# Two-layer hybrid model: differential attention, latent attention, state-space scan, neighbourhood attention, feed-forward

A Trainium2 kernel in Tile, and a series of changes to it. Each change is traced through the code, then its result is given.

The residual `x` for 512 grid tokens and 256 context tokens stays in SBUF while `run` passes it through feed-forward blocks and two mixers. Most projections hold their operands as F32R high and low parts, and `mm3` issues three TensorE matmuls for each product into PSUM tiles from `ps` and `pb`, which VectorE and ScalarE evacuate, mostly into the rotating `u` tiles. Each mixer is a list of generators that `pipeline` advances in stages, while a second generator, the filler, issues projection matmuls between the stages at a rate set by `share`; `fill_until` runs the filler until a needed result exists. In `mixer_cd`, `na_v` writes values to the DRAM tile `vspill`, `na_load` reads them back as key blocks, and `na_unit` forms scores, adds the `rpb` bias, exponentiates and multiplies by the values. Tile derives the semaphores from the order in which the code reads and writes each tile.

## The inputs

The reference program's inputs, by name, type and shape:

~~~text
x: float32 [1, 512, 1024]
c: float32 [1, 1024]
ctx: float32 [1, 256, 1024]
c_ctx: float32 [1024]
w_mod: float32 [2, 1024, 9216]
b_mod: float32 [2, 9216]
g_ffn1: float32 [2, 1024]
w_ffn1_in: float32 [2, 1024, 5632]
w_ffn1_out: float32 [2, 2816, 1024]
g_mix: float32 [2, 1024]
g_ffn2: float32 [2, 1024]
w_ffn2_in: float32 [2, 1024, 5632]
w_ffn2_out: float32 [2, 2816, 1024]
ab_w_in: float32 [1, 1024, 1984]
ab_lam_q1: float32 [1, 64]
ab_lam_k1: float32 [1, 64]
ab_lam_q2: float32 [1, 64]
ab_lam_k2: float32 [1, 64]
ab_g_subln: float32 [1, 128]
ab_g_q: float32 [1, 256]
ab_w_uq: float32 [1, 256, 768]
ab_g_kv: float32 [1, 128]
ab_w_ukv: float32 [1, 128, 1024]
ab_w_out: float32 [1, 1024, 1024]
cd_w_in: float32 [1, 1024, 4640]
cd_conv_w: float32 [1, 5, 2048]
cd_conv_b: float32 [1, 2048]
cd_dt_bias: float32 [1, 2, 16]
cd_a_log: float32 [1, 2, 16]
cd_d_skip: float32 [1, 2, 16]
cd_g_norm: float32 [1, 1024]
cd_rpb: float32 [1, 8, 15, 31]
cd_w_out: float32 [1, 1536, 1024]
g_final: float32 [1024]
~~~

## The kernel

This version passes the check below. Parts that the changes do not touch are left out, as marked.

~~~python
import math
from contextlib import ExitStack, nullcontext
import numpy as np
import concourse.bass as bass
import concourse.tile as tile
from concourse import mybir
F32 = mybir.dt.float32
F32R = mybir.dt.float32r
BF16 = mybir.dt.bfloat16
AF = mybir.ActivationFunctionType
ALU = mybir.AluOpType
AX = mybir.AxisListType
P = 128
D = 1024
KD = D // P
NX = 512
NC = 256
T = NX + NC
FF = 2816
NFT = FF // P
EPS = 1e-6
GRID_W = 64
SLOT = 774
NU = 39
STREAMS = ((0, 0, NX), (1, NX, NC))
FINE = ((0, 0, 256), (0, 256, 256), (1, NX, NC))
def fine(streams):
    return FINE if len(streams) == 2 else FINE[:2]
class Acc:
    def __init__(self, parts):
        self.parts = parts
    def at(self, m, c0, n):
        for (p0, ap) in self.parts:
            if p0 <= c0 and c0 + n <= p0 + ap.shape[-1]:
                return ap[:m, c0 - p0:c0 - p0 + n]
        raise AssertionError
# ... lines 37 to 43 left out
MLA_SCALE = 192.0 ** -0.5
LAMBDA_INIT = 0.8 - 0.6 * math.exp(0.0)
ROT = [(i + 16) % 32 for i in range(32)]
CONST_COLS = 128 + 256 + 2 + 2
class Hybrid:
    def __init__(self, es, tc, a):
        self.tc, self.nc, self.a = tc, tc.nc, a
        pool = lambda n, b, **k: es.enter_context(tc.tile_pool(name=n, bufs=b, **k))
# ... lines 52 to 65 left out
    def u(self, n=T, dt=F32, name="u"):
        t = self.pu.tile([P, SLOT], dt, tag="u", name=name)
        return t[:, :n]
    def sm(self, n, name, bufs=None, dt=F32):
        k = {} if bufs is None else {"bufs": bufs}
        return self.psm.tile([P, n], dt, tag=f"sm_{name}", name=name, **k)
    def ps(self, name="ps"):
        return self.pps.tile([P, 1024], F32, tag="ps", name=name)
    def pb(self, name="pb"):
        return self.ppb.tile([P, 512], F32, tag="pb", name=name)
    def wraw(self, src):
        n = src.shape[-1]
        r = self.pwr.tile([P, 1024], F32, tag="wr", name="wraw")[:, :n]
# ... lines 79 to 85 left out
    def wload(self, src, pool=False):
# ... lines 87 to 89 left out
        H = self.pwh.tile([P, 1024], F32R, tag="wH", name="wH")[:, :n]
        L = self.pwh.tile([P, 1024], F32R, tag="wL", name="wL")[:, :n]
# ... lines 92 to 94 left out
    def wfeed(self, srcs):
        self.wsrcs.extend(srcs)
    def wahead(self, n):
        while len(self.wq) < n and self.wsrcs:
            self.wq.append(self.wload(self.wsrcs.pop(0)))
    def wtake(self, n):
        self.wahead(n)
        out, self.wq = self.wq[:n], self.wq[n:]
        return out
    def mm3(self, out, l, r, start, stop):
        mm = self.nc.tensor.matmul
        mm(out, l[0], r[0], start=start, stop=False)
        mm(out, l[0], r[1], start=False, stop=False)
        mm(out, l[1], r[0], start=False, stop=stop)
    def acc2(self, name):
        return Acc([(0, self.ps(name))])
    def acc2b(self, name):
        return Acc([(0, self.pb(name)), (NX, self.pb(name))])
    def accs(self, n, name):
        return [self.acc2(name) if i < 2 else self.acc2b(name) for i in range(n)]
# ... lines 115 to 122 left out
    def proj(self, blocks, streams, rhs, nk, ks=None):
        for (s, c0, n) in streams:
            for k in ks or range(nk):
                for acc, (WH, WL), w0, wk, m in blocks:
                    lo = w0 + wk * k
                    self.mm3(acc.at(m, c0, n), (WH[:, lo:lo + m], WL[:, lo:lo + m]),
                             (rhs[0][k][:, c0:c0 + n], rhs[1][k][:, c0:c0 + n]), k == 0, k == nk - 1)
    def split(self, src, H, L, pool=False):
        nc = self.nc
        nc.scalar.copy(H, src)
        (nc.gpsimd if pool else nc.vector).tensor_tensor(L, src, H.bitcast(F32), ALU.subtract)
    def stacked(self, f, n, key, name):
        nc = self.nc
        S = [self.u(n, F32R, name + "S") for _ in range(2)]
        L = self.u(n, F32R, name + "L")
# ... lines 138 to 143 left out
    def score2(self, outs, q, k, qs, chunks):
        mm = self.nc.tensor.matmul
        for c0, ks in chunks:
# ... lines 147 to 149 left out
            for e, out in outs:
                r = slice(64 * e, 64 * e + 64)
                mm(out[:, c0:c0 + n], q[0][e][r, qs], k[1][r, ks], start=False, stop=True)
    def evac_split(self, src, H, L, scale=None):
        nc = self.nc
        if scale is None:
# ... lines 156 to 166 left out
    def spawn(self, gen):
        if next(gen, self) is not self:
            self.active.append(gen)
    def step(self):
        stages = list(reversed(self.active))
        for g in stages:
            if next(g, self) is self:
                self.active.remove(g)
            self.fill_some(self.share / len(stages))
    def pipeline(self, items):
        for it in items:
            if callable(it):
# ... lines 179 to 185 left out
    def fill_until(self, cond):
        while not cond():
            self.credit -= next(self.filler, 0.0)
# ... lines 189 to 201 left out
    def load(self):
        nc, a = self.nc, self.a
        c = self.pc
        self.cst = c.tile([P, CONST_COLS], F32, name="cst")
# ... lines 206 to 210 left out
        self.x = c.tile([P, KD, T], F32, name="x")
        self.bmod = c.tile([P, 2, 9, KD], F32, name="bmod")
        nc.scalar.dma_start(self.bmod, a["bmod"])
        self.gcol = c.tile([P, 7, KD], F32, name="gcol")
        nc.scalar.dma_start(self.gcol, a["gcol"])
        self.neghalf = c.tile([P, 8], F32, name="neghalf")
        nc.gpsimd.memset(self.neghalf, -0.5)
        self.mod = [c.tile([P, 9, KD, 2], F32, name=f"mod{l}") for l in range(2)]
        self.gsc = c.tile([P, 6, KD, 2], F32, name="gsc")
        self.half = c.tile([P, 4, KD, 2], F32, name="half")
    def load_small(self):
        nc, a, c = self.nc, self.a, self.pc
        self.absmall = c.tile([P, 8], F32, name="absmall")
        nc.scalar.dma_start(self.absmall, a["absmall"])
        self.convw = c.tile([P, 16, 6], F32, name="convw")
        nc.scalar.dma_start(self.convw, a["convw"])
        self.rows = c.tile([P, 3, 32], F32, name="rows")
        nc.scalar.dma_start(self.rows, a["cdrows"].unsqueeze(0).to_broadcast((P, 3, 32)))
    def load_x(self):
        for k in range(KD):
            self.nc.sync.dma_start(self.x[:, k], self.a["xT"][:, k])
    def silu_c(self):
# ... lines 233 to 235 left out
        self.sc = self.pc.tile([P, KD, 32], F32, name="sc")
# ... lines 237 to 279 left out
    def half_scale(self, l, which):
        i = l * 2 + which
        ns = 1 if l == 1 and which == 1 else 2
        self.nc.vector.tensor_scalar(self.half[:, i, :, :ns], self.mod[l][:, 2 + 6 * which, :, :ns], 0.5, None, ALU.mult)
# ... lines 284 to 321 left out
    def spread(self, r, n):
        bc = self.pb("bc") if n <= 512 else self.ps("bc")
        for t in range(n // P):
            self.nc.tensor.transpose(bc[:, t * P:(t + 1) * P], r[:, t:t + 1].to_broadcast([P, P]), self.ident)
        return bc[:, :n]
    def norm_begin(self, apart):
        self.acc = self.u(T, name="acc")
        self.sql = self.u(T, name="sql") if apart else None
# ... lines 330 to 340 left out
    def norm_next(self, l, which, streams):
        self.nrm = (l, which, fine(streams))
        self.hH = self.hL = None
        self.stats = {}
    def norm_stat(self, ci):
        s, c0, n = self.nrm[2][ci]
        self.stats[ci] = self.rstd((self.acc,) if self.sql is None else (self.acc, self.sql), c0, n, D, EPS)
    def norm_apply(self, ci):
# ... lines 349 to 363 left out
        def scaled(k):
            ts[k] = self.u(n, name="nt")
            nc.vector.scalar_tensor_tensor(ts[k], self.x[:, k, c0:c0 + n], self.gsc[:, gidx, k, s:s + 1], bc, ALU.mult, ALU.mult)
        for k in range(2):
            scaled(k)
        for k in range(KD):
            t, shift = ts.pop(k), self.mod[l][:, shift_j, k, s:s + 1]
            H, L = self.hH[k][:, c0:c0 + n], self.hL[k][:, c0:c0 + n]
# ... lines 372 to 388 left out
    def norm_first(self):
# ... lines 390 to 400 left out
        def ready():
# ... lines 402 to 405 left out
            for k in range(KD):
# ... lines 407 to 415 left out
                for (s, c0, n) in STREAMS:
                    H = self.hH[k][:, c0:c0 + n]
# ... lines 418 to 421 left out
    def resid(self, acc, d, ch, scal, norm):
        s, c0, n = ch
        xs = self.x[:, d, c0:c0 + n]
        self.nc.vector.scalar_tensor_tensor(xs, acc.at(P, c0, n), scal[:, d, s:s + 1], xs, ALU.mult, ALU.add)
        if norm and n == 256 and d >= KD - 3:
            self.norm_add(d, c0, n)
# ... lines 428 to 459 left out
    def ffn_feed(self, l, which):
        win, wout = self.a[f"win{l}{which}"], self.a[f"wout{l}{which}"]
        f0 = 0
        for nf in (8, 7, 7):
            self.wfeed([win[2 * f0 + j] for j in range(2 * nf)])
            self.wfeed([wout[d][:, f0 * P:(f0 + nf) * P] for d in range(KD)])
            f0 += nf
    def ffn(self, l, which, streams, rate, norm, feed, ready=None):
# ... lines 468 to 471 left out
        for gi, nf in enumerate((8, 7, 7)):
# ... lines 473 to 476 left out
            while i < len(order):
# ... lines 478 to 498 left out
                for acc, (f, half) in zip(accs, take):
# ... lines 500 to 503 left out
                    else:
# ... lines 505 to 507 left out
                        H, L = self.u(n, F32R, "gH"), self.u(n, F32R, "gL")
# ... lines 509 to 515 left out
            f0 += nf
    def rope(self, acc, dst, scale):
        nc = self.nc
        for (c0, n, ap) in acc.pieces(T):
# ... lines 520 to 524 left out
        nc.vector.tensor_tensor(dst[:, :NX], dst[:, :NX], rot, ALU.add)
    def rope_split(self, src, scale, name, put):
        f = self.u(T, name="ropef")
        self.rope(src, f, scale)
        yield
        put(self.stacked(f, T, name == "k", name))
    def softmax_parts(self, ps, cols):
        nc = self.nc
        nm = self.sm(1, "nm")
# ... lines 534 to 539 left out
        return p, r, s
    def transposes(self, src, n, out):
        for t in range(n):
            self.nc.tensor.transpose(out[:, t * P:(t + 1) * P], src[:, t * P:(t + 1) * P], self.ident)
# ... lines 544 to 551 left out
    def key_chunks(self, qt):
        return ((0, NX), (NX, NC)) if qt < 4 else ((NX, NC),)
    def mixer_ab(self):
# ... lines 555 to 572 left out
        nlam = self.pc.tile([P, 1], F32, name="nlam")
# ... lines 574 to 581 left out
        def head_block(hd, which, acc=None):
            put = lambda v: qk.__setitem__((hd, which), v)
            acc = block(2 * hd + which) if acc is None else acc
            yield from self.rope_split(acc, 1.0 if which else 0.125, "qk"[which], put)
        cat = [None] * 8
        nc.vector.tensor_scalar(small[:, 4:5], small[:, 0:1], 1.0 - LAMBDA_INIT, None, ALU.mult)
        def to_cat(o, gcol, idx):
            H, L = self.u(T, F32R, "catH"), self.u(T, F32R, "catL")
# ... lines 590 to 602 left out
        def pv(at, kts, v, hd):
            po = self.pb("po")
            for i, kt in enumerate(kts):
                nc.tensor.matmul(po[:, :P], at[:, i * P:(i + 1) * P], v[hd][:, kt],
                                 start=i == 0, stop=i == len(kts) - 1)
            return po[:, :P]
        ods, sss = {}, {}
        def diff(hd, qt):
            if qt == 0:
                ods[hd] = self.u(T, name="od")
                sss[hd] = self.sm(8, "dss", 2)
            o, ss = ods[hd], sss[hd]
            q, k = qk[(hd, 0)], qk[(hd, 1)]
            kts = range(6) if qt < 4 else range(4, 6)
            n = len(kts)
            off = kts[0] * P
            qs = slice(qt * P, (qt + 1) * P)
            pr = []
            for c in range(2):
                sc = self.ps("sc")
                self.score2([(c, sc)], q, k, qs, [(c0 - off, slice(c0, c0 + w)) for c0, w in self.key_chunks(qt)])
                pr.append(self.softmax_parts(sc, n * P))
            (p0, r0, s0), (p1, r1, _) = pr
            rho = self.sm(1, "rho")
            nc.vector.scalar_tensor_tensor(rho, s0, nlam, r1, ALU.mult, ALU.mult)
            nc.vector.scalar_tensor_tensor(p0, p1, rho, p0, ALU.mult, ALU.add)
            yield
            at = turned(p0, n)
            yield
            po = pv(at, kts, vd, hd)
            nc.vector.tensor_scalar(o[:, qs], po, r0, None, ALU.mult)
            nc.scalar.activation(po, o[:, qs], AF.Square, accum_out=ss[:, qt:qt + 1])
            if qt == 5:
                yield
                v = self.sm(8, "v")[:, :6]
                nc.vector.tensor_scalar(v, ss[:, :6], 1.0 / P, EPS, ALU.mult, ALU.add)
                r = self.sm(8, "r")[:, :6]
                nc.gpsimd.tensor_tensor(r, v, self.neghalf[:, :6], ALU.pow)
                o3 = o.rearrange("p (t e) -> p t e", e=P)
                nc.vector.tensor_tensor(o3, o3, r.unsqueeze(2).to_broadcast([P, 6, P]), ALU.mult)
                yield
                to_cat(o, small[:, 4:5], hd)
        lat = {}
        def mla(hd, qt):
            if qt == 0:
                ods[4 + hd] = self.u(T, name="om")
            o = ods[4 + hd]
            rows = slice(64 * (hd % 2), 64 * (hd % 2) + 64)
            qn, kn, qr, kr = lat["qn"][hd], lat["kn"][hd], lat["qr"][hd // 2], lat["kr"]
            kts = range(6) if qt < 4 else range(4, 6)
            n = len(kts)
            off = kts[0] * P
            qs = slice(qt * P, (qt + 1) * P)
            sc = self.ps("sc")
            for (c0, w) in self.key_chunks(qt):
                out = sc[:, c0 - off:c0 - off + w]
                self.mm3(out, (qn[0][:, qs], qn[1][:, qs]), (kn[0][:, c0:c0 + w], kn[1][:, c0:c0 + w]), True, False)
                qe = qr[0][hd % 2]
                nc.tensor.matmul(out, qe[:, qs], kr[0][:, c0:c0 + w], start=False, stop=False)
                nc.tensor.matmul(out, qe[rows, qs], kr[1][rows, c0:c0 + w], start=False, stop=True)
            p, r, _ = self.softmax_parts(sc, n * P)
            yield
# ... lines 665 to 668 left out
            if qt == 5:
                yield
                to_cat(o, None, 4 + hd)
        half_w = lambda half: lambda d: a["wabo"][d][:, half * 512:(half + 1) * 512]
        half_rhs = lambda half: ([c[0] for c in cat[4 * half:4 * half + 4]], [c[1] for c in cat[4 * half:4 * half + 4]])
        self.wfeed([a["wabqk"][3]] + [a["wabv"][i] for i in range(4)] + [a["wabqk"][i] for i in range(4, 12)]
                   + [a["wuq"][0], a["wukv"], a["wuq"][1]])
        accs = self.accs(3, "pq")
        self.head([(acc, w, 0, P, P) for acc, w in zip(accs, self.wtake(3))])
        items = [head_block(i // 2, i % 2, acc) for i, acc in enumerate(accs)] + [head_block(1, 1)]
        vd = [self.u(T, name="vh").rearrange("p (t e) -> p t e", e=P) for _ in range(4)]
        def values():
            vp = [self.ps("vp") for _ in range(2)]
            vb = [vp[0][:, 0:512], vp[0][:, 512:1024], vp[1][:, 0:512], vp[1][:, 512:1024], self.pb("vp"), self.pb("vp")]
            for kp in range(4):
                w = self.wtake(1)[0]
                self.wahead(1)
                for kk in range(2):
                    k = 2 * kp + kk
                    for t in range(6):
                        self.mm3(vb[t],
                                 (h[0][k][:, t * P:(t + 1) * P], h[1][k][:, t * P:(t + 1) * P]),
                                 (w[0][:, kk * 512:(kk + 1) * 512], w[1][:, kk * 512:(kk + 1) * 512]),
                                 k == 0, k == KD - 1)
            for t in range(6):
                self.head_values(vb[t], t, vd)
            yield
        items.append(values())
        items.append(lambda: self.start_fill(self.ab_fill(h, qk, small, lat)))
        for hd in range(4):
            items.append(lambda s=(2.5, 3.0, 3.0, 4.0)[hd]: self.set_share(s))
            items.append(lambda hd=hd: self.fill_until(lambda: (hd, 1) in qk))
            for qt in range(6):
                items.append(diff(hd, qt))
        items.append(lambda: self.set_share(0.8))
        for hd in range(4):
            items.append(lambda hd=hd: self.fill_until(lambda: len(lat.get("kn", ())) > hd))
            for qt in range(6):
                items.append(mla(hd, qt))
        items.append(lambda: self.fill_some(1000.0))
        self.pipeline(items)
        self.wfeed([half_w(i)(d) for i in range(2) for d in range(KD)])
        self.ffn_feed(0, 1)
        self.out_proj(4, half_rhs(0), STREAMS, self.mod[0][:, 5], None)
        self.out_proj(4, half_rhs(1), STREAMS, self.mod[0][:, 5], (0, 2, STREAMS))
    def start_fill(self, gen):
        self.filler, self.credit = gen, 0.0
    def set_share(self, s):
        self.share = s
    def quanta(self, blocks, streams, rhs, nk, quantum):
        done = 0.0
        for (_, c0, n) in streams:
            for k in range(nk):
                for acc, (WH, WL), w0, wk, m in blocks:
                    lo = w0 + wk * k
                    self.mm3(acc.at(m, c0, n), (WH[:, lo:lo + m], WL[:, lo:lo + m]),
                             (rhs[0][k][:, c0:c0 + n], rhs[1][k][:, c0:c0 + n]), k == 0, k == nk - 1)
                    done += 3 * n / 2400.0
                if done >= quantum:
                    yield done
                    done = 0.0
        if done:
            yield done
    def pieces(self, w, w0, wk, nk, rhs, quantum, evac):
        for (_, c0, n) in STREAMS:
            acc = self.pb("pf")
            done = 0.0
            for k in range(nk):
# ... lines 737 to 739 left out
                done += 3 * n / 2400.0
                if done >= quantum and k < nk - 1:
                    yield done
                    done = 0.0
            evac(c0, n, acc[:, :n])
            yield done
    def rope_x(self, dst):
        nc = self.nc
        rot = self.u(NX, name="rot")
        nc.vector.stream_shuffle(rot, dst[:, :NX], mask=ROT)
        nc.vector.tensor_tensor(rot, rot, self.rsin, ALU.mult)
        nc.vector.tensor_tensor(dst[:, :NX], dst[:, :NX], self.rcos, ALU.mult)
        nc.vector.tensor_tensor(dst[:, :NX], dst[:, :NX], rot, ALU.add)
    def ab_fill(self, h, qk, small, lat):
        nc = self.nc
        def take():
            w = self.wtake(1)[0]
            self.wahead(1)
            return w
        def projected(w, w0, nk, rhs, scale, rope, put, name):
            f = self.u(T, name="pf")
            def evac(c0, n, ap):
                nc.scalar.activation(f[:, c0:c0 + n], ap, AF.Copy, scale=scale)
                if rope and c0 == 0:
                    self.rope_x(f)
            yield from self.pieces(w, w0, P, nk, rhs, 1.2, evac)
            if name is None:
                put(f)
                return
            if name == "kr":
                H, L = self.u(T, F32R, name + "H"), self.u(T, F32R, name + "L")
                self.split(f, H, L)
                put((H, L))
            else:
                put(self.stacked(f, T, name == "k", name))
        for hd in (2, 3):
            for wh in range(2):
                yield from projected(take(), 0, KD, h, 1.0 if wh else 0.125, True,
                                     lambda v, key=(hd, wh): qk.__setitem__(key, v), "qk"[wh])
        raw = []
        for i in range(2):
            yield from projected(take(), 0, KD, h, 1.0, False, raw.append, None)
        def squares(fs):
            acc = self.u(T, name="lacc")
# ... lines 784 to 789 left out
        def scaled(r, fs, gs):
            for (_, c0, n) in STREAMS:
                bc = self.spread(r[:, c0 // P:(c0 + n) // P], n)
                for f, g in zip(fs, gs):
                    nc.vector.scalar_tensor_tensor(f[:, c0:c0 + n], f[:, c0:c0 + n], g, bc, ALU.mult, ALU.mult)
        def parts(fs, key):
            lat[key] = ([], [])
            for f in fs:
                H, L = self.u(T, F32R, "latH"), self.u(T, F32R, "latL")
                self.split(f, H, L)
                lat[key][0].append(H)
                lat[key][1].append(L)
        acc = squares(raw[:2])
        yield from projected(take(), 0, KD, h, 1.0, False, raw.append, None)
        rq = self.rstd((acc,), 0, T, 256, EPS)
        acc = squares(raw[2:])
        kr = projected(take(), 0, KD, h, 1.0, True, lambda v: lat.__setitem__("kr", v), "kr")
        for i in range(2):
            yield next(kr)
# ... lines 809 to 816 left out
        parts(raw[2:], "ckv")
        def evac_to(H, L, scale):
            return lambda c0, n, ap: self.evac_split(ap, H[:, c0:c0 + n], L[:, c0:c0 + n], scale)
        lat.update(qn=[], kn=[], qr=[], v=[self.u(T, name="vh").rearrange("p (t e) -> p t e", e=P) for _ in range(4)])
# ... lines 821 to 827 left out
        def query(b):
            H, L = self.u(T, F32R, "qnH"), self.u(T, F32R, "qnL")
            yield from self.pieces(wq, b * 256, P, 2, lat["cq"], 1.2, evac_to(H, L, MLA_SCALE))
            lat["qn"].append((H, L))
        for hd in range(4):
# ... lines 833 to 837 left out
            H, L = self.u(T, F32R, "knH"), self.u(T, F32R, "knL")
            yield from self.pieces(wkv, hd * P, P, 1, ckv, 1.2, evac_to(H, L, None))
            lat["kn"].append((H, L))
    def mixer_cd(self):
# ... lines 842 to 845 left out
        dsum = self.pc.tile([P, 16], F32, name="dsum")
        nc.vector.tensor_tensor(dsum, rows[:, 2, 0:16], rows[:, 2, 16:32], ALU.add)
        yspill = self.pd.tile([KD, P, NX], F32, name="yspill")
        vspill = self.pd.tile([T, 512], F32, name="vspill")
        csd = self.pd.tile([4, 2, 16, P], F32, name="csd")
# ... lines 851 to 868 left out
        def tcol(t):
            return t * P if t < 4 else 514 + (t - 4) * P
# ... lines 871 to 878 left out
        grp = [{"x": [None, None]} for _ in range(4)]
        def take():
            w = self.wtake(1)[0]
            self.wahead(1)
            return w
# ... lines 884 to 894 left out
        def xbc(g, kind):
            p = self.acc2("pxbc")
            yield from self.quanta([(p, take(), 0, P, P)], STREAMS[:1] if kind == "c" else STREAMS, h, KD, 1.2)
            self.spawn(xbc_done(g, kind, p))
        def xbc_first(kinds):
            accs = self.accs(3, "pxbc")
            self.head([(acc, w, 0, P, P) for acc, w in zip(accs, self.wtake(3))])
            return [xbc_done(0, kind, acc) for kind, acc in zip(kinds, accs)]
# ... lines 903 to 922 left out
        tt = self.pc.tile([P, 192], F32, name="dtv")
        dtt = self.pc.tile([P, 192], F32, name="dtt")
        cs = self.pc.tile([P, 2, 6, 16], F32, name="cs")
        ecs = self.pc.tile([P, 2, 6, 16], F32, name="ecs")
        etot = self.pc.tile([P, 2, 6, 16], F32, name="etot")
        wst = self.pc.tile([P, 2, 6, 16], F32, name="wst")
        ldt = self.pc.tile([P, 192], F32, name="ldt")
        ldd = ldt.rearrange("p (t d c) -> p d t c", d=2, c=16)
        dtd = dtt.rearrange("p (t d c) -> p d t c", d=2, c=16)
        def dt_proj():
            p = self.acc2("pdt")
            yield from self.quanta([(p, take(), 0, 32, 32)], STREAMS, h, KD, 1.2)
            self.spawn(steps(p))
        def steps(p):
# ... lines 937 to 990 left out
            for dr in range(2):
                nc.vector.tensor_copy(csT[32 * dr:32 * dr + 16], pct[32 * dr:32 * dr + 16, :])
                nc.sync.dma_start(csd[:, dr].rearrange("t h l -> h t l"),
                                  csT[32 * dr:32 * dr + 16].rearrange("h (t l) -> h t l", l=P))
        xcols = [self.x[:, k, NX:T] for k in range(KD)]
        hs = lambda g: slice(4 * g, 4 * g + 4)
        x4 = lambda g: [x.rearrange("p (t h d) -> p t h d", h=2, d=64) for x in grp[g]["x"]]
        seqs = ((4, 5, 0, 1, 2), (5, 4, 3, 2, 1))
        def states(g):
            xws = []
            for dr in range(2):
                xw = []
                for b in range(2):
                    w_ = self.u(T, name="xw")
                    w3 = w_.rearrange("p (t h d) -> p t h d", h=2, d=64)
                    sc = wst[:, dr, :, 4 * g + 2 * b:4 * g + 2 * b + 2].unsqueeze(3).to_broadcast([P, 6, 2, 64])
                    nc.vector.tensor_tensor(w3, x4(g)[b], sc, ALU.mult)
                    xw.append(w_)
                xws.append(xw)
            yield
            yield
            prev = [None, None]
            for i in range(5):
                for dr in range(2):
                    t = seqs[dr][i]
                    pst = self.pb("pst")
                    for b in range(2):
                        nc.tensor.matmul(pst[:, b * P:(b + 1) * P], grp[g]["b"][:, t * P:(t + 1) * P], xws[dr][b][:, t * P:(t + 1) * P],
                                         start=True, stop=True)
                    if i == 0:
                        S = self.u(256, name="S")
                        nc.scalar.copy(S, pst[:, :256])
                    else:
                        S = xcols[4 * dr + ((i - 1) if dr == 0 else (4 - i))]
                        S3 = S.rearrange("p (h d) -> p h d", d=64)
                        nc.vector.tensor_tensor(S3, prev[dr].rearrange("p (h d) -> p h d", d=64),
                                                etot[:, dr, t, hs(g)].unsqueeze(2).to_broadcast([P, 4, 64]), ALU.mult)
                        nc.vector.tensor_tensor(S, S, pst[:, :256], ALU.add)
                    prev[dr] = S
        gs = {}
        def chunk(g, t):
# ... lines 1032 to 1036 left out
            bT, cT, xx = grp[g]["bT"], grp[g]["cT"], x4(g)
            ts = slice(t * P, (t + 1) * P)
            E = self.pe.tile([P, 1024], F32, tag="E", name="E")
            E4 = E.rearrange("p (d h l) -> p d h l", d=2, h=4)
            nc.sync.dma_start(E4, csd[t, :, hs(g), :].unsqueeze(0).to_broadcast((P, 2, 4, P)))
            yd = self.u(T, name="yd")
            for b in range(2):
# ... lines 1044 to 1051 left out
            for dr in range(2):
                for hh in range(4):
                    e_, hd = E4[:, dr, hh], 4 * g + hh
                    nc.scalar.activation(e_, e_, AF.Relu, scale=-1.0, bias=cs[:, dr, t, hd:hd + 1])
                    nc.scalar.activation(e_, e_, AF.Exp, scale=-1.0, bias=ldd[:, dr, t, hd:hd + 1])
            nc.vector.tensor_tensor(E4, E4, gm3.unsqueeze(2).to_broadcast([P, 2, 4, P]), ALU.mult)
            nc.vector.tensor_tensor(E4[:, 0], E4[:, 0], E4[:, 1], ALU.add)
# ... lines 1059 to 1082 left out
            for i in range(4):
                y = ytiles[i // 2][:, (i % 2) * 256:(i % 2) * 256 + 256]
                nc.vector.scalar_tensor_tensor(y, y, r[:, i:i + 1], gn, ALU.mult, ALU.mult)
            yield
            for b in range(2):
                pt = self.pb("pyt")
                for i in range(4):
                    nc.tensor.transpose(pt[:, i * P:(i + 1) * P],
                                        ytiles[i // 2][:, (i % 2) * 256 + b * P:(i % 2) * 256 + (b + 1) * P], self.ident)
                o = self.u(512, name="yT")
                nc.scalar.copy(o, pt)
                nc.sync.dma_start(yspill[2 * g + b], o)
                spilled.append(2 * g + b)
        vgrid = vspill[0:NX].rearrange("(c r) d -> c r d", r=8)
        nqk, nsp, vpc, orow, oT = {}, {}, {}, {}, [None] * 4
        def na_v(half):
            px = self.ps("pvx")
            pc = self.pb("pvc")
            for hf in range(2):
                w = take()
                for kk in range(4):
                    k = hf * 4 + kk
                    for t in range(6):
                        out = px[:, t * 256:(t + 1) * 256] if t < 4 else pc[:, (t - 4) * 256:(t - 3) * 256]
                        self.mm3(out, (h[0][k][:, t * P:(t + 1) * P], h[1][k][:, t * P:(t + 1) * P]),
                                 (w[0][:, kk * 256:(kk + 1) * 256], w[1][:, kk * 256:(kk + 1) * 256]),
                                 k == 0 and t % 2 == 0, k == KD - 1 and t % 2 == 1)
                    yield 1.92
            cols = slice(half * 256, half * 256 + 256)
            for j in range(3):
                v = self.u(512, name="vn")
                if j % 2:
                    nc.vector.tensor_copy(v, px[:, 512:1024])
                else:
                    nc.scalar.copy(v, pc if j else px[:, 0:512])
                v3 = v.rearrange("p (t d) -> p t d", t=2)
                if j == 2:
                    nc.sync.dma_start(vspill[NX:T, cols].rearrange("(t p) d -> p t d", p=P), v3)
                    continue
                for rr in range(2):
                    nc.sync.dma_start(vgrid[:, 4 * j + rr:4 * j + rr + 3:2, cols], v3[64 * rr:64 * rr + 64])
        def na_load(half):
            for r0, cbs in ((0, (0, 2, 4)), (64, (1, 3, 5)), (384, (6, 8, 9))):
                v = self.u(T, name="vt")
                src = vspill[r0:r0 + 3 * P, half * 256:(half + 1) * 256].rearrange("(t p) d -> p t d", p=P)
                nc.sync.dma_start(v.rearrange("p (t d) -> p t d", t=3), src)
                for i, cb in enumerate(cbs):
                    vpc[(half, cb)] = v[:, i * 256:(i + 1) * 256]
            yield
        def na_proj(i):
            n = T if i % 2 else NX
            acc = self.acc2("pn")
            yield from self.quanta([(acc, take(), 0, P, P)], STREAMS if n > NX else STREAMS[:1], h, KD, 1.2)
            p = acc.parts[0][1]
            f = self.u(n, name="nf")
            to, frm = ("p (c w r) -> p c w r", "p (r c w) -> p c w r") if i % 2 else ("p (c r w) -> p c r w", "p (r c w) -> p c r w")
            nc.scalar.activation(f[:, 0:NX].rearrange(to, c=8, w=8), p[:, 0:NX].rearrange(frm, r=8, w=8), AF.Copy,
                                 scale=1.0 if i % 2 else 0.125)
            if n > NX:
                nc.scalar.copy(f[:, NX:T], p[:, NX:T])
            nqk[i] = f
        def na_split(i):
            nsp[i] = self.stacked(nqk.pop(i), T if i % 2 else NX, i % 2, "n")
            if i % 2:
                hp = i // 2
                nsp[("b", hp)] = [self.u(T, name="rpb") for _ in range(2)]
                for e_ in range(2):
                    nc.sync.dma_start(nsp[("b", hp)][e_], a["rpb"][2 * hp + e_])
            yield
        vkeys = ((0, 2), (1, 3), (3, 5), (4, 6))
        kstart = (0, 64, 192, 256)
        pat = (0, 1, 1, 2)
        def na_unit(hp, gq):
            q, k, bias = nsp[2 * hp], nsp[2 * hp + 1], nsp[("b", hp)]
            sc = self.ps("nsc")
            sc2 = sc.rearrange("p (e k) -> p e k", e=2)
            qs = slice(gq * P, (gq + 1) * P)
            self.score2([(e_, sc2[:, e_]) for e_ in range(2)], q, k, qs, ((0, slice(kstart[gq], kstart[gq] + 256)), (256, slice(NX, T))))
            for e_ in range(2):
                nc.vector.tensor_tensor(sc2[:, e_, 0:256], sc2[:, e_, 0:256], bias[e_][:, pat[gq] * 256:pat[gq] * 256 + 256], ALU.add)
            nm = self.sm(2, "nnm", 4)
            nc.vector.tensor_reduce(nm, sc2, op=ALU.max, axis=AX.X, negate=True)
            s = self.sm(2, "nsum", 4)
            ps = []
            for e_ in range(2):
                p = self.u(512, name="np")
                nc.scalar.activation(p, sc2[:, e_], AF.Exp, bias=nm[:, e_:e_ + 1], scale=1.0, accum_out=s[:, e_:e_ + 1])
                ps.append(p)
            r = self.sm(2, "nrs", 4)
            nc.vector.reciprocal(r, s)
            yield
            ats = []
            for e_ in range(2):
                pt = self.pb("npt")
                self.transposes(ps[e_], 4, pt)
                at = self.u(512, name="nat")
                if e_:
                    nc.vector.tensor_copy(at, pt)
                else:
                    nc.scalar.copy(at, pt)
                ats.append(at)
            yield
            if gq == 0:
                orow[hp] = self.u(512, name="no")
            po = self.pb("npo")
            vk = [vpc[(hp // 2, cb)] for cb in vkeys[gq] + (8, 9)]
            for e_ in range(2):
                nc.tensor.matmul(po[64 * e_:64 * e_ + 64, P:2 * P], r[:, e_:e_ + 1].to_broadcast([P, 64]), self.ident,
                                 start=True, stop=True, tile_position=(0, 64 * e_))
            for i in range(4):
                for e_ in range(2):
                    c0 = (hp % 2) * P + e_ * 64
                    nc.tensor.matmul(po[64 * e_:64 * e_ + 64, :P], vk[i][:, c0:c0 + 64], ats[e_][:, i * P:(i + 1) * P],
                                     start=i == 0, stop=i == 3, tile_position=(0, 64 * e_))
            o = orow[hp]
            nc.scalar.copy(o[:, qs], po[:, P:2 * P])
            nc.vector.tensor_tensor(o[:, qs], po[:, :P], o[:, qs], ALU.mult)
            if gq < 3:
                return
            yield
            H, L = self.u(NX, F32R, "oH"), self.u(NX, F32R, "oL")
            pp = orow[hp].rearrange("p (c r w) -> p r c w", r=8, w=8)
            nat = lambda ap: ap.rearrange("p (r c w) -> p r c w", r=8, w=8)
            nc.scalar.copy(nat(H), pp)
            nc.vector.tensor_tensor(nat(L), pp, nat(H).bitcast(F32), ALU.subtract)
            oT[hp] = (H, L)
        def project_out():
            ys = [None] * 8
            def fetch(b):
                f = self.u(NX, name="yld")
                nc.sync.dma_start(f, yspill[b])
                H, L = self.u(NX, F32R, "yH"), self.u(NX, F32R, "yL")
                self.split(f, H, L)
                ys[b] = (H, L)
            left = list(range(8))
            for half in range(2):
                while len(left) > 4 - 4 * half:
                    while left[0] not in spilled:
                        yield -1.0
                    fetch(left.pop(0))
                if not half:
                    yield 0.0
                for d in range(KD):
                    if d >= 1 and left and left[0] in spilled:
                        fetch(left.pop(0))
                    acc = Acc([(0, self.pb("po"))])
                    yield from self.quanta([(acc, take(), 0, P, P)], STREAMS[:1], hl(ys[4 * half:4 * half + 4]), 4, 1.2)
                    self.resid(acc, d, STREAMS[0], self.mod[1][:, 5], False)
        hl = lambda v: ([c[0] for c in v], [c[1] for c in v])
        kinds = ("b", "x0", "x1", "c")
        order = [("dt",), ("c", 0), ("z", 0), ("v", 0)]
        for g in range(1, 4):
            order += [(kind, g) for kind in kinds] + [("z", g)] + ([("v", 1)] if g == 1 else [])
        order += [("n", i) for i in range(8)]
        for o in order:
            kind, g = o[0], o[-1]
            if kind == "dt":
                self.wfeed([a["wdt"]])
            elif kind == "z":
                self.wfeed([a["wz"][g, hf] for hf in range(2)])
            elif kind == "v":
                self.wfeed([a["wnv"][g, hf] for hf in range(2)])
            elif kind == "n":
                self.wfeed([a["wnqk"][g]])
            else:
                self.wfeed([a["wxbc"][{"b": 8 + g, "x0": 2 * g, "x1": 2 * g + 1, "c": 12 + g}[kind]]])
        self.wfeed([a["wcdo1"][d][:, half * 512:(half + 1) * 512] for half in range(2) for d in range(KD)])
        self.wfeed([a["wcdo2"][d] for d in range(KD)])
        self.ffn_feed(1, 1)
        reached, allowed, spilled = [], [], []
        def projections():
            for o in order:
                kind, g = o[0], o[-1]
                while kind == "b" and g not in allowed:
                    yield -1.0
                gen = {"dt": dt_proj, "z": lambda: gate(g), "v": lambda: na_v(g), "n": lambda: na_proj(g)}.get(kind, lambda: xbc(g, kind))
                yield from gen()
                reached.append(o)
            yield from project_out()
        def upto(o):
            return lambda: self.fill_until(lambda: o in reached)
        items = [lambda: self.set_share(6.0)] + xbc_first(("b", "x0", "x1"))
        items.insert(1, lambda: self.start_fill(projections()))
        items += [None] * 5
        budget = (7.7, 5.5, 7.3, 6.0)
        for g in range(4):
            items += [upto(("z", g)), None, None, lambda g=g: self.set_share(budget[g]), states(g), lambda g=g: allowed.append(g + 1)]
            for t in range(4):
                items.append(chunk(g, t))
                if (g, t) == (3, 1):
                    items.append(na_load(0))
                if (g, t) == (3, 2):
                    items += [upto(("n", 1)), na_split(0), na_split(1)]
        items.append(lambda: self.set_share(1.85))
        for hp in range(4):
            for gq in range(4):
                items.append(na_unit(hp, gq))
                if hp < 3 and gq in (1, 2):
                    items += [upto(("n", 2 * hp + 1 + gq)), na_split(2 * hp + 1 + gq)]
                if hp == 1 and gq == 0:
                    items.append(na_load(1))
        items.append(lambda: self.fill_some(1000.0))
        self.pipeline(items)
        self.out_proj(4, hl(oT), STREAMS[:1], self.mod[1][:, 5], (1, 2, STREAMS[:1]))
    def run(self, out):
        a = self.a
# ... lines 1289 to 1299 left out
        self.ffn_feed(0, 0)
        self.ffn(0, 0, STREAMS, 1.0, (0, 1, STREAMS), lambda: self.wfeed([a["wabqk"][i] for i in range(3)]), ready)
        self.mixer_ab()
        self.queue_mods(1, range(0, 5))
        self.ffn(0, 1, STREAMS, 0.7, (1, 0, STREAMS), lambda: self.ffn_feed(1, 0))
        self.queue_mods(1, range(5, 9))
        self.ffn(1, 0, STREAMS, 0.6, (1, 1, STREAMS), lambda: self.wfeed([a["wxbc"][i] for i in (8, 0, 1)]))
        self.mixer_cd()
        self.ffn(1, 1, STREAMS[:1], 0, (None, None, STREAMS[:1]), lambda: None)
        self.norm_apply(1)
def _consts():
# ... lines 1311 to 1325 left out
    freqs = (np.float32(10000.0) ** (-np.arange(nf, dtype=np.float32) / np.float32(nf))).astype(np.float32)
    ar, ac = row[:, None] * freqs, col[:, None] * freqs
    ang = np.concatenate([ar, ar, ac, ac], axis=-1).astype(np.float32)
    cos, sin = np.cos(ang), np.sin(ang)
    sign = np.where((np.arange(64) % 32) < 16, -1.0, 1.0).astype(np.float32)
    tab = np.stack([cos.T, (sin * sign).T], axis=1)
    return np.ascontiguousarray(np.concatenate([tab, tab], axis=0).astype(np.float32))
def _rpb_index():
    q = np.arange(P)
    cb, r, c8 = q // 64, (q // 8) % 8, q % 8
    ql = cb * 8 + c8
    key = np.arange(256)
    kb, kc8, kr = key // 64, (key // 8) % 8, key % 8
    dr = np.broadcast_to(kr[None] - r[:, None] + 7, (P, 256))
    dcs, ins = [], []
    for g, b0 in ((0, 0), (1, 1), (3, 4)):
        qcol = (16 * g + ql)[:, None]
        kcol = (8 * b0 + kb * 8 + kc8)[None]
        lo = np.clip(qcol - 8, 0, GRID_W - 16)
        ok = (kcol >= lo) & (kcol < lo + 16)
        ins.append(ok)
        dcs.append(np.where(ok, kcol - qcol + 15, 31))
    dc = np.stack(dcs, 1)
    return np.broadcast_to(dr[:, None], dc.shape), dc
def _layout(i):
    f = lambda v: np.ascontiguousarray(v)
    i = {k: np.asarray(v) for k, v in i.items()}
    o = {}
    xa = np.concatenate([i["x"][0], i["ctx"][0]], 0)
# ... lines 1355 to 1367 left out
    for l in range(2):
        for which, nm in enumerate(("ffn1", "ffn2")):
            wi, wo = i[f"w_{nm}_in"][l], i[f"w_{nm}_out"][l]
            o[f"win{l}{which}"] = f(wi.reshape(KD, P, 2, NFT, P).transpose(3, 2, 1, 0, 4).reshape(2 * NFT, P, D))
# ... lines 1372 to 1376 left out
    qk = ab[:, :1024].reshape(D, 2, 4, P).transpose(0, 2, 1, 3).reshape(D, 1024)
    kr = ab[:, 1920:1984]
    o["wabqk"] = colblk(np.concatenate([qk, ab[:, 1536:1920], kr, kr], 1))
    uq = i["ab_w_uq"][0].reshape(256, 4, 192)
    uqp = np.concatenate([w for h in (0, 2) for w in (uq[:, h, :128], uq[:, h, 128:], uq[:, h + 1, 128:], uq[:, h + 1, :128])], 1)
# ... lines 1382 to 1406 left out
def hybrid_kernel(tc, args, out):
    with ExitStack() as es:
        Hybrid(es, tc, args).run(out)
def kernel(**inputs):
    import concourse.bacc as _bacc
    from concourse.bass_utils import run_bass_kernel_spmd as _run
    arrays = _layout(inputs)
    nc = _bacc.Bacc("TRN2", target_bir_lowering=False, num_devices=1)
    args, feed = {}, {}
    for name, v in arrays.items():
        feed[f"in_{name}"] = v
        args[name] = nc.dram_tensor(f"in_{name}", v.shape, mybir.dt.from_np(v.dtype), kind="ExternalInput").ap()
    out = nc.dram_tensor("out_y", (P, KD, NX), F32, kind="ExternalOutput").ap()
# ... lines 1420 to 1425 left out
~~~

## The check

Each version is built for the chip and then run in the instruction-level simulator with its race detector on. The run must end, and the outputs must be finite and agree with the reference within bounds. A version can fail by a data race (a PSUM bank conflict among them), a semaphore race, a deadlock, NaN or inf, wrong values, a read of memory that it has not written, or a refusal by the build. The simulator fills memory that was never written with NaN and refuses most reads of bytes that still belong to an earlier tile. Tile gives a tile its slot at its first write; tiles of one tag take their slots in the order in which the code first writes them, while other ready work may be reordered; a deadlock over slots is found when the kernel is built.

## Change 1, to the kernel above

~~~diff
--- before.py
+++ after.py
@@ -1335,7 +1335,7 @@
     cb, r, c8 = q // 64, (q // 8) % 8, q % 8
     ql = cb * 8 + c8
     key = np.arange(256)
-    kb, kc8, kr = key // 64, (key // 8) % 8, key % 8
+    kb, kr, kc8 = key // 64, (key // 8) % 8, key % 8
     dr = np.broadcast_to(kr[None] - r[:, None] + 7, (P, 256))
     dcs, ins = [], []
     for g, b0 in ((0, 0), (1, 1), (3, 4)):
~~~

The change makes `_rpb_index` decode each of the 256 key positions as block, row, column where it decoded block, column, row. Two things are to be checked: whether the key order of the `rpb` bias equals the order in which `na_proj` writes keys into `f` for odd `i`, and whether it equals the order in which `na_load` puts value rows into `vpc`.

For odd `i`, `na_proj` copies through `"p (c w r) -> p c w r"` with `c=8, w=8`, so the key of block c, column w, row r lands at column 64c + 8w + r of `f`. `score2` reads 256 of these columns from `kstart[gq]`, whole blocks, so the scores keep that order. The changed line takes `kr` from `(key // 8) % 8` and `kc8` from `key % 8`, which is 64 · block + 8 · row + column. Take pattern 1 (`b0` 1) and `qcol` 17, where `lo` is 9. Position 1 holds column 8, outside the window, yet the table reads `kcol` 9 and accepts it. Position 8 holds column 9, inside, yet the table reads 8 and assigns 31.

`vgrid` numbers the rows of `vspill` as 8 · column + row, and `na_load` reads 128 consecutive rows, so partition p of `vpc[(half, cb)]` is column 8cb + p // 8, row p % 8, for the grid blocks. Values and keys agree; the bias agrees with neither. Only 8 of the 64 positions in a block, those with equal row and column, are decoded as the key that they hold. The softmax weights are wrong for both halves of the heads.

Verdict: it gives wrong values.

Result: the version gave wrong values.

~~~text
output 0 (1, 512, 1024): relative error 4.698e-02 (under 2e-2 is asked for); farthest at (0, 341, 531): 10.480081558227539 for 5.042092800140381
~~~

## Change 2, to the kernel above

This one passes the check and is taken as given; a later change starts from it.

~~~diff
--- before.py
+++ after.py
@@ -1092,7 +1092,6 @@
                 o = self.u(512, name="yT")
                 nc.scalar.copy(o, pt)
                 nc.sync.dma_start(yspill[2 * g + b], o)
-                spilled.append(2 * g + b)
         vgrid = vspill[0:NX].rearrange("(c r) d -> c r d", r=8)
         nqk, nsp, vpc, orow, oT = {}, {}, {}, {}, [None] * 4
         def na_v(half):
@@ -1207,26 +1206,18 @@
             nc.vector.tensor_tensor(nat(L), pp, nat(H).bitcast(F32), ALU.subtract)
             oT[hp] = (H, L)
         def project_out():
-            ys = [None] * 8
-            def fetch(b):
-                f = self.u(NX, name="yld")
-                nc.sync.dma_start(f, yspill[b])
-                H, L = self.u(NX, F32R, "yH"), self.u(NX, F32R, "yL")
-                self.split(f, H, L)
-                ys[b] = (H, L)
-            left = list(range(8))
             for half in range(2):
-                while len(left) > 4 - 4 * half:
-                    while left[0] not in spilled:
-                        yield -1.0
-                    fetch(left.pop(0))
-                if not half:
-                    yield 0.0
+                ys = []
+                for b in range(4 * half, 4 * half + 4):
+                    f = self.u(NX, name="yld")
+                    nc.sync.dma_start(f, yspill[b])
+                    H, L = self.u(NX, F32R, "yH"), self.u(NX, F32R, "yL")
+                    self.split(f, H, L)
+                    ys.append((H, L))
+                yield 0.0
                 for d in range(KD):
-                    if d >= 1 and left and left[0] in spilled:
-                        fetch(left.pop(0))
                     acc = Acc([(0, self.pb("po"))])
-                    yield from self.quanta([(acc, take(), 0, P, P)], STREAMS[:1], hl(ys[4 * half:4 * half + 4]), 4, 1.2)
+                    yield from self.quanta([(acc, take(), 0, P, P)], STREAMS[:1], hl(ys), 4, 1.2)
                     self.resid(acc, d, STREAMS[0], self.mod[1][:, 5], False)
         hl = lambda v: ([c[0] for c in v], [c[1] for c in v])
         kinds = ("b", "x0", "x1", "c")
@@ -1249,7 +1240,7 @@
         self.wfeed([a["wcdo1"][d][:, half * 512:(half + 1) * 512] for half in range(2) for d in range(KD)])
         self.wfeed([a["wcdo2"][d] for d in range(KD)])
         self.ffn_feed(1, 1)
-        reached, allowed, spilled = [], [], []
+        reached, allowed = [], []
         def projections():
             for o in order:
                 kind, g = o[0], o[-1]
@@ -1273,7 +1264,7 @@
                     items.append(na_load(0))
                 if (g, t) == (3, 2):
                     items += [upto(("n", 1)), na_split(0), na_split(1)]
-        items.append(lambda: self.set_share(1.85))
+        items.append(lambda: self.set_share(2.0))
         for hp in range(4):
             for gq in range(4):
                 items.append(na_unit(hp, gq))
~~~

## Change 3, on top of change 2

~~~diff
--- before.py
+++ after.py
@@ -696,7 +696,7 @@
         items.append(values())
         items.append(lambda: self.start_fill(self.ab_fill(h, qk, small, lat)))
         for hd in range(4):
-            items.append(lambda s=(2.5, 3.0, 3.0, 4.0)[hd]: self.set_share(s))
+            items.append(lambda s=(2.5, 3.0, 3.0, 2.7)[hd]: self.set_share(s))
             items.append(lambda hd=hd: self.fill_until(lambda: (hd, 1) in qk))
             for qt in range(6):
                 items.append(diff(hd, qt))
@@ -1092,7 +1092,7 @@
                 o = self.u(512, name="yT")
                 nc.scalar.copy(o, pt)
                 nc.sync.dma_start(yspill[2 * g + b], o)
-        vgrid = vspill[0:NX].rearrange("(c r) d -> c r d", r=8)
+        vgrid = vspill[0:NX].rearrange("(r c w) d -> c r w d", r=8, w=8)
         nqk, nsp, vpc, orow, oT = {}, {}, {}, {}, [None] * 4
         def na_v(half):
             px = self.ps("pvx")
@@ -1114,19 +1114,20 @@
                     nc.vector.tensor_copy(v, px[:, 512:1024])
                 else:
                     nc.scalar.copy(v, pc if j else px[:, 0:512])
-                v3 = v.rearrange("p (t d) -> p t d", t=2)
-                if j == 2:
-                    nc.sync.dma_start(vspill[NX:T, cols].rearrange("(t p) d -> p t d", p=P), v3)
-                    continue
-                for rr in range(2):
-                    nc.sync.dma_start(vgrid[:, 4 * j + rr:4 * j + rr + 3:2, cols], v3[64 * rr:64 * rr + 64])
+                dst = vspill[j * 256:(j + 1) * 256, half * 256:(half + 1) * 256].rearrange("(t p) d -> p t d", p=P)
+                nc.sync.dma_start(dst, v.rearrange("p (t d) -> p t d", t=2))
         def na_load(half):
-            for r0, cbs in ((0, (0, 2, 4)), (64, (1, 3, 5)), (384, (6, 8, 9))):
+            cols = slice(half * 256, (half + 1) * 256)
+            for grp3 in ((0, 2, 1), (3, 5, 4), (6, 8, 9)):
                 v = self.u(T, name="vt")
-                src = vspill[r0:r0 + 3 * P, half * 256:(half + 1) * 256].rearrange("(t p) d -> p t d", p=P)
-                nc.sync.dma_start(v.rearrange("p (t d) -> p t d", t=3), src)
-                for i, cb in enumerate(cbs):
-                    vpc[(half, cb)] = v[:, i * 256:(i + 1) * 256]
+                for i, cb in enumerate(grp3):
+                    dst = v[:, i * 256:(i + 1) * 256]
+                    if cb < 7:
+                        for j in range(2):
+                            nc.sync.dma_start(dst[64 * j:64 * j + 64], vgrid[cb + j][:, :, cols])
+                    else:
+                        nc.sync.dma_start(dst, vspill[NX + (cb - 8) * P:NX + (cb - 7) * P, cols])
+                    vpc[(half, cb)] = dst
             yield
         def na_proj(i):
             n = T if i % 2 else NX
@@ -1134,9 +1135,8 @@
             yield from self.quanta([(acc, take(), 0, P, P)], STREAMS if n > NX else STREAMS[:1], h, KD, 1.2)
             p = acc.parts[0][1]
             f = self.u(n, name="nf")
-            to, frm = ("p (c w r) -> p c w r", "p (r c w) -> p c w r") if i % 2 else ("p (c r w) -> p c r w", "p (r c w) -> p c r w")
-            nc.scalar.activation(f[:, 0:NX].rearrange(to, c=8, w=8), p[:, 0:NX].rearrange(frm, r=8, w=8), AF.Copy,
-                                 scale=1.0 if i % 2 else 0.125)
+            nc.scalar.activation(f[:, 0:NX].rearrange("p (c r w) -> p c r w", c=8, w=8),
+                                 p[:, 0:NX].rearrange("p (r c w) -> p c r w", r=8, w=8), AF.Copy, scale=1.0 if i % 2 else 0.125)
             if n > NX:
                 nc.scalar.copy(f[:, NX:T], p[:, NX:T])
             nqk[i] = f
@@ -1260,11 +1260,7 @@
             items += [upto(("z", g)), None, None, lambda g=g: self.set_share(budget[g]), states(g), lambda g=g: allowed.append(g + 1)]
             for t in range(4):
                 items.append(chunk(g, t))
-                if (g, t) == (3, 1):
-                    items.append(na_load(0))
-                if (g, t) == (3, 2):
-                    items += [upto(("n", 1)), na_split(0), na_split(1)]
-        items.append(lambda: self.set_share(2.0))
+        items += [lambda: self.set_share(2.0), upto(("n", 1)), na_load(0), na_split(0), na_split(1)]
         for hp in range(4):
             for gq in range(4):
                 items.append(na_unit(hp, gq))
@@ -1326,7 +1322,7 @@
     cb, r, c8 = q // 64, (q // 8) % 8, q % 8
     ql = cb * 8 + c8
     key = np.arange(256)
-    kb, kc8, kr = key // 64, (key // 8) % 8, key % 8
+    kb, kr, kc8 = key // 64, (key // 8) % 8, key % 8
     dr = np.broadcast_to(kr[None] - r[:, None] + 7, (P, 256))
     dcs, ins = [], []
     for g, b0 in ((0, 0), (1, 1), (3, 4)):
~~~

The change stores values in token order, gathers column blocks in `na_load`, reorders keys in `na_proj` and `_rpb_index`, moves the first loads and splits after the chunks, and lowers one share. Two things are to be checked: whether `f`, `rpb` and `vpc` use one key order, and whether each `vgrid[cb + j]` copy puts row `r`, column `w` on partition `8 * r + w` of its half.

Both parities in `na_proj` now copy through `"p (c r w) -> p c r w"`, so a grid key sits at column 64c + 8r + w of `f`. `_rpb_index` takes `kr` from `(key // 8) % 8` and `kc8` from `key % 8`, the same formula. `kstart` 0, 64, 192, 256 means blocks 0, 1, 3, 4, the first entries of `vkeys`.

`na_v` stores partition p of token tile 2j + t at row 256j + 128t + p, so `vspill` row 64r + 8c + w is grid row r, block c, column w. `"(r c w) d -> c r w d"` makes `vgrid[cb + j]` 8 by 8 rows with r outside w, and the copy puts them on partitions 64j + 8r + w. Blocks 8 and 9 take 128 context rows each. `f`, `rpb` and `vpc` share one order.

`upto(("n", 1))` precedes the moved items, and `("v", 0)` stands before `("n", 1)` in `order`. Those items no longer step the filler at 6.0 ahead of `chunk(3, 3)`, so `project_out` loads `yspill` no sooner against the chunks than in the version it starts from. The 2.7 only paces a filler that `fill_until` gates.

Verdict: it passes the check.

Result: the version passed the check.

## Change 4, on top of change 3

~~~diff
--- before.py
+++ after.py
@@ -1107,7 +1107,6 @@
                                  (w[0][:, kk * 256:(kk + 1) * 256], w[1][:, kk * 256:(kk + 1) * 256]),
                                  k == 0 and t % 2 == 0, k == KD - 1 and t % 2 == 1)
                     yield 1.92
-            cols = slice(half * 256, half * 256 + 256)
             for j in range(3):
                 v = self.u(512, name="vn")
                 if j % 2:
@@ -1135,8 +1134,9 @@
             yield from self.quanta([(acc, take(), 0, P, P)], STREAMS if n > NX else STREAMS[:1], h, KD, 1.2)
             p = acc.parts[0][1]
             f = self.u(n, name="nf")
-            nc.scalar.activation(f[:, 0:NX].rearrange("p (c r w) -> p c r w", c=8, w=8),
-                                 p[:, 0:NX].rearrange("p (r c w) -> p c r w", r=8, w=8), AF.Copy, scale=1.0 if i % 2 else 0.125)
+            to, frm = ("p (c w r) -> p c w r", "p (r c w) -> p c w r") if i % 2 else ("p (c r w) -> p c r w", "p (r c w) -> p c r w")
+            nc.scalar.activation(f[:, 0:NX].rearrange(to, c=8, w=8), p[:, 0:NX].rearrange(frm, r=8, w=8), AF.Copy,
+                                 scale=1.0 if i % 2 else 0.125)
             if n > NX:
                 nc.scalar.copy(f[:, NX:T], p[:, NX:T])
             nqk[i] = f
~~~

The change removes the `cols` assignment from `na_v` and makes `na_proj` write the keys of odd `i` in block, column, row order. Two things are to be checked: whether that key order in `f` matches both the `rpb` bias from `_rpb_index` and the value rows that `na_load` puts into `vpc`, and whether no remaining line of `na_v` reads `cols`.

With `to` as `"p (c w r) -> p c w r"` for odd `i`, a grid key of block c, column w, row r goes to column 64c + 8w + r of `f`. In the version it starts from, `_rpb_index` decodes `kb, kr, kc8`, so the bias at a position belongs to 64 · block + 8 · row + column. `na_load` fills 64 partitions from `vgrid[cb + j]`, whose axes are row outside column, so `vpc` holds 8 · row + column as well. Neither of these lines is in the diff.

Take pattern 1 and `qcol` 17, with `lo` 9. Position 8 of the first block now scores column 9, row 0. The bias there is for `kcol` 8, row 1, which fails `ok` and gets 31, and the value on partition 8 is column 8, row 1. Scores meet the bias and value of another key at 56 of the 64 positions in each block.

`dst` in `na_v` selects `half * 256:(half + 1) * 256` itself, and `na_load` binds its own `cols`, so the removed assignment had no reader. The attention output is wrong through the key order alone.

Verdict: it gives wrong values.

Result: the version gave wrong values.

~~~text
output 0 (1, 512, 1024): relative error 5.932e-02 (under 2e-2 is asked for); farthest at (0, 255, 95): -1.9324661493301392 for 5.015059471130371
~~~

## Change 5, to the kernel above

~~~diff
--- before.py
+++ after.py
@@ -1135,9 +1135,8 @@
             yield from self.quanta([(acc, take(), 0, P, P)], STREAMS if n > NX else STREAMS[:1], h, KD, 1.2)
             p = acc.parts[0][1]
             f = self.u(n, name="nf")
-            to, frm = ("p (c w r) -> p c w r", "p (r c w) -> p c w r") if i % 2 else ("p (c r w) -> p c r w", "p (r c w) -> p c r w")
-            nc.scalar.activation(f[:, 0:NX].rearrange(to, c=8, w=8), p[:, 0:NX].rearrange(frm, r=8, w=8), AF.Copy,
-                                 scale=1.0 if i % 2 else 0.125)
+            nc.scalar.activation(f[:, 0:NX].rearrange("p (c r w) -> p c r w", c=8, w=8),
+                                 p[:, 0:NX].rearrange("p (r c w) -> p c r w", r=8, w=8), AF.Copy, scale=1.0 if i % 2 else 0.125)
             if n > NX:
                 nc.scalar.copy(f[:, NX:T], p[:, NX:T])
             nqk[i] = f
~~~

The change makes `na_proj` write queries and keys alike in block, row, column order, where odd `i` used block, column, row. Two things are to be checked: whether the row order that `na_v` and `na_load` give `vpc` through `vgrid` equals the new key order in `f`, and whether the key axis that `_rpb_index` gives `rpb` equals it too.

`vgrid` is `vspill[0:NX].rearrange("(c r) d -> c r d", r=8)`, so a grid value lies at row 8 · column + row. `na_v` writes rows `4 * j + rr` and that plus 2 from partitions `64 * rr` on, which puts every token at its place. `na_load` reads 128 consecutive rows, so partition p of `vpc[(half, cb)]` is column 8cb + p // 8, row p % 8, for the grid blocks. The new copy puts a grid key at 64c + 8r + w of `f`. Partition 1 of block 0 therefore holds the value of column 0, row 1, while score column 1 is the key of column 1, row 0. The two orders meet only where row equals column, 8 positions of 64.

`_rpb_index` decodes `kb, kc8, kr` from `key // 64`, `(key // 8) % 8` and `key % 8`, so the bias follows the value order and not the new key order. For pattern 1 and `qcol` 17, `lo` is 9: position 1 now scores column 9, inside the window, while the table reads `kcol` 8 and assigns 31. `na_unit` therefore adds one key's bias to another key's score and applies the resulting weight to the first key's value.

Verdict: it gives wrong values.

Result: the version gave wrong values.

~~~text
output 0 (1, 512, 1024): relative error 5.932e-02 (under 2e-2 is asked for); farthest at (0, 255, 95): -1.9324663877487183 for 5.015059471130371
~~~
